# A change to a kernel

A Trainium2 kernel in Tile. Each change is traced through the code before it is run; then its result is given, and at the end why.

## The inputs

From the reference program:

~~~python
D_MODEL = 2048
BATCH = 1
SEQ = 256
DEPTH = 1
D_MIX = D_MODEL
GMLP_WIDTH = D_MIX // 2
GMLP_GROUP = 128
GMLP_HEADS = GMLP_WIDTH // GMLP_GROUP
CHUNK = 128
V_HEAD = 128
MLA_WIDTH = D_MIX - GMLP_WIDTH
MLA_HEADS = MLA_WIDTH // V_HEAD
QK_NOPE = 128
QK_ROPE = 64
Q_RANK = D_MODEL // 4
KV_RANK = D_MODEL // 8
IN_COLS = 2 * GMLP_WIDTH + Q_RANK + KV_RANK + QK_ROPE
D_FF = ((8 * D_MODEL // 3 + 255) // 256) * 256
Q_BLOCK = 128
ROPE_THETA = 10000.0
EPS = 1e-6
N_MOD = 9
kernel_name = "hybrid_gmlp_mla_macaron_adaln_encoder"
_first_inputs = setup_inputs
_narrow_inputs = setup_inputs
~~~

The reference program's inputs, by name, type and shape:

~~~text
x: float32 [1, 256, 2048]
c: float32 [1, 2048]
positions: int32 [1, 256]
w_ada: float32 [1, 2048, 18432]
b_ada: float32 [1, 18432]
ffn1_norm: float32 [1, 2048]
ffn1_w_gate: float32 [1, 2048, 5632]
ffn1_w_up: float32 [1, 2048, 5632]
ffn1_w_down: float32 [1, 5632, 2048]
mix_norm: float32 [1, 2048]
w_in: float32 [1, 2048, 2880]
gmlp_v_norm: float32 [1, 1024]
gmlp_w_s: float32 [1, 8, 128, 128]
gmlp_b_s: float32 [1, 8, 128]
q_lat_norm: float32 [1, 512]
w_uq: float32 [1, 512, 1536]
kv_lat_norm: float32 [1, 256]
w_ukv: float32 [1, 256, 2048]
q_nope_norm: float32 [1, 128]
q_rope_norm: float32 [1, 64]
k_nope_norm: float32 [1, 128]
k_rope_norm: float32 [1, 64]
out_norm_gmlp: float32 [1, 1024]
out_norm_mla: float32 [1, 1024]
w_out: float32 [1, 2048, 2048]
ffn2_norm: float32 [1, 2048]
ffn2_w_gate: float32 [1, 2048, 5632]
ffn2_w_up: float32 [1, 2048, 5632]
ffn2_w_down: float32 [1, 5632, 2048]
final_norm: float32 [1, 2048]
~~~

## The kernel

This version passes the check below. Parts that the changes do not touch are left out, as marked.

~~~python
import math
from contextlib import ExitStack
import concourse.bass as bass
import concourse.tile as tile
from concourse import mybir
from concourse._compat import with_exitstack
F32 = mybir.dt.float32
F32R = mybir.dt.float32r
I32 = mybir.dt.int32
AF = mybir.ActivationFunctionType
ALU = mybir.AluOpType
AX = mybir.AxisListType
PSUM = bass.MemoryType.PSUM
P = 128
D = 2048
T = 256
KT = D // P
FF = 5632
NPG = 22
HALF_PG = 11
FK = 22
GROUPS = (3, 3, 3, 3, 4)
HEADS = 8
EPS = 1e-6
SCALE = (128 + 64) ** -0.5
SH1, SC1, G1, SH2, SC2, G2, SH3, SC3, G3 = range(9)
COLS = {}
_at = 0
for _name, _n in (
    ("b_ada", 144), ("ffn1_norm", 16), ("mix_norm", 16), ("ffn2_norm", 16), ("final_norm", 16),
    ("q_lat_norm", 4), ("kv_lat_norm", 2), ("q_nope_norm", 1), ("k_nope_norm", 1),
    ("out_norm_gmlp", 8), ("out_norm_mla", 8), ("b_s", 8), ("q_rope_norm", 64), ("k_rope_norm", 64),
    ("inv_freq", 64), ("ident", 128), ("c", 16),
):
    COLS[_name] = (_at, _n)
    _at += _n
NCST = _at
def _parts(value, bits, n):
    out = []
    for _ in range(n - 1):
        e = math.floor(math.log2(value))
        q = 2.0 ** (e - bits + 1)
        part = math.floor(value / q) * q
        out.append(part)
        value -= part
    out.append(value)
    return out
TWO_PI_PARTS = _parts(2.0 * math.pi, 11, 4)
@with_exitstack
def encoder_layer(ctx: ExitStack, tc: tile.TileContext, xT, pos, cst, vnorm, w_ada, gu1k, gu1, dn1,
# ... lines 51 to 53 left out
    const = ctx.enter_context(tc.tile_pool(name="const", bufs=1))
    rawp = ctx.enter_context(tc.tile_pool(name="rawp", bufs=5))
    splitp = ctx.enter_context(tc.tile_pool(name="splitp", bufs=3))
    nslot = ctx.enter_context(tc.tile_pool(name="nslot", bufs=1))
    tmp = ctx.enter_context(tc.tile_pool(name="tmp", bufs=2))
    psum = ctx.enter_context(tc.tile_pool(name="psum", bufs=4, space=PSUM))
    h = const.tile([P, KT, T], F32, name="h")
    cs = const.tile([P, NCST], F32, name="cs")
    cb = const.tile([P, D], F32, name="cb")
    mods = const.tile([P, 9, KT], F32, name="mods")
    stats = const.tile([P, 192], F32, name="stats")
    ones_d = const.tile([P, 1], F32, name="ones_d")
    ones_w = const.tile([P, 1], F32, name="ones_w")
    half_m = const.tile([P, 16], F32, name="half_m")
    cosn = const.tile([P, 2, 32], F32, name="cosn")
    sinn = const.tile([P, 2, 32], F32, name="sinn")
    def col(name, a=0, b=None):
        s, n = COLS[name]
        return cs[:, s + a : s + (n if b is None else b)]
    ident = col("ident")
    b_ada = col("b_ada").rearrange("p (m d) -> p m d", m=9)
    sync.dma_start(cs, cst)
    for q in range(4):
        sync.dma_start(h[:, 4 * q : 4 * q + 4], xT[:, 4 * q : 4 * q + 4])
    pool.memset(ones_d, 1.0 / D)
    pool.memset(ones_w, 2.0 / D)
    pool.memset(half_m, -0.5)
    mark = {"stat": 0, "dve": None}
    def stat(n):
        at = mark["stat"]
        mark["stat"] = at + n
        return stats[:, at : at + n]
    def bank(tag, name):
        return psum.tile([P, 512], F32, tag=tag, name=name)
    def mm(out, w, x, start, stop):
        pe.matmul(out, w, x, start=start, stop=stop, skip_group_check=True)
    def mod_col(m, d, pieces=1, pinned=False):
        w = rawp.tile([P, D], F32, tag="raw", name=f"ada{m}_{d}")
        sync.dma_start(w, w_ada[m, d])
        def product():
            acc = mods[:, m, d : d + 1]
            for i in range(pieces):
                sl = slice(i * D // pieces, (i + 1) * D // pieces)
                dve.tensor_tensor_reduce(out=w[:, sl], in0=w[:, sl], in1=cb[:, sl], scale=0.5,
                                         scalar=acc if i else 0.0, op0=ALU.mult, op1=ALU.add, accum_out=acc)
        if pinned:
            with tc.issue_after(mark["dve"].ins):
                product()
        else:
            product()
    def mod_end(m, d0, d1, kind, gain=None):
        v = mods[:, m, d0:d1]
        dve.tensor_tensor(v, v, b_ada[:, m, d0:d1], op=ALU.add)
        if kind == "scale":
            dve.scalar_tensor_tensor(v, v, 1.0, col(gain, d0, d1), op0=ALU.add, op1=ALU.mult)
        elif kind == "gate":
            dve.tensor_scalar(v, v, 0.25, None, op0=ALU.mult)
    plan = []
    for m, kind, gain in ((SC2, "scale", "mix_norm"), (SH2, "shift", None), (G2, "plain", None),
                          (SC3, "scale", "ffn2_norm"), (SH3, "shift", None), (G3, "gate", None)):
        plan += [(m, d, kind, gain) for d in range(KT)]
    def ada(n, pieces=1):
        for _ in range(min(n, len(plan))):
            m, d, kind, gain = plan.pop(0)
            mod_col(m, d, pieces, True)
            if d == KT - 1:
                mod_end(m, 0, KT, kind, gain)
    def split(src, n=D, cut=D // 2):
        raw = rawp.tile([P, D], F32, tag="raw", name="raw")
        sync.dma_start(raw[:, :n], src)
        out = []
        for a, b in ((0, cut), (cut, n)):
            hi = splitp.tile([P, D // 2], F32R, tag="hi", name="whi")[:, : b - a]
            lo = splitp.tile([P, D // 2], F32R, tag="lo", name="wlo")[:, : b - a]
            act.copy(hi, raw[:, a:b])
            mark["dve"] = dve.tensor_tensor(lo, raw[:, a:b], hi.bitcast(F32), op=ALU.subtract)
            out.append((hi, lo))
        return out
    def rstd(ss, n):
        r = stat(n)
        dve.tensor_scalar(ss, ss, EPS, None, op0=ALU.add)
        pool.tensor_tensor(r, ss, half_m[:, :n], op=ALU.pow)
        return r
    class RowNorm:
        def __init__(self, tiles):
            self.acc = tmp.tile([P, T], F32, tag="acc", name="acc")
            self.last = tiles - 1
        def add(self, d, src):
            if d == 0:
                act.activation(self.acc, src, AF.Square)
                return
            sq = tmp.tile([P, T], F32, tag="sq", name="sq")
            act.activation(sq, src, AF.Square)
            if d == self.last:
                self.sq = sq
            else:
                dve.tensor_tensor(self.acc, self.acc, sq, op=ALU.add)
        def done(self, weight):
            ps = bank("aux", "ps_ss")
            for t in range(2):
                tok = slice(t * P, t * P + P)
                mm(ps[:, t : t + 1], self.acc[:, tok], weight, True, False)
                mm(ps[:, t : t + 1], self.sq[:, tok], weight, False, True)
            return spread(ps)
    def spread(ps):
        ss = stat(2)
        dve.tensor_scalar(ss, ps[:, 0:2], EPS, None, op0=ALU.add)
        r = stat(2)
        pool.tensor_tensor(r, ss, half_m[:, :2], op=ALU.pow)
        rb = bank("aux", "ps_rb")
        for t in range(2):
            mm(rb[:, t * P : t * P + P], r[:, t : t + 1].to_broadcast([P, P]), ident, True, True)
        return rb[:, :T]
    def new_n():
        return (nslot.tile([P, KT, T], F32R, tag="nh", name="nh"), nslot.tile([P, KT, T], F32R, tag="nl", name="nl"))
    def make_n(n, rb, d, sh, gs):
        nr = tmp.tile([P, T], F32, tag="nr", name="nr")
        s = mods[:, sh, d : d + 1]
        hi, lo = n[0][:, d], n[1][:, d]
        dve.scalar_tensor_tensor(nr, h[:, d], mods[:, gs, d : d + 1], rb, op0=ALU.mult, op1=ALU.mult)
        act.activation(hi, nr, AF.Identity, bias=s)
        dve.scalar_tensor_tensor(lo, nr, s, hi.bitcast(F32), op0=ALU.add, op1=ALU.subtract)
    def acc_of(banks, f):
        return banks[f // 2][:, (f % 2) * T : (f % 2) * T + T]
    def gu_chunk(w, banks, n, kt0, nk, first, last):
        kts = [range(kt0, kt0 + (nk + 1) // 2), range(kt0 + (nk + 1) // 2, kt0 + nk)]
        for (whi, wlo), ks in zip(w, kts):
            hi, lo = (x.rearrange("p (k f c) -> p k f c", k=len(ks), f=4) for x in (whi, wlo))
            for k, kt in enumerate(ks):
                for f in range(4):
                    o = acc_of(banks, f)
                    mm(o, hi[:, k, f], n[0][:, kt], first and kt == kt0 and f % 2 == 0, False)
                    mm(o, hi[:, k, f], n[1][:, kt], False, False)
            for k, kt in enumerate(ks):
                for f in range(4):
                    mm(acc_of(banks, f), lo[:, k, f], n[0][:, kt], False, last and kt == kt0 + nk - 1)
    def swiglu(ftmp, src, slot):
        g, u = src[:, :T], src[:, T:]
        th = ftmp.tile([P, T], F32, tag="th", name="th")
        s = ftmp.tile([P, T], F32, tag="sg", name="sg")
        a = ftmp.tile([P, T], F32, tag="a", name="a")
        act.activation(th, g, AF.Tanh, scale=0.5)
        dve.scalar_tensor_tensor(s, th, 1.0, g, op0=ALU.add, op1=ALU.mult)
        dve.tensor_tensor(a, s, u, op=ALU.mult)
        act.copy(slot[:, 0], a)
        dve.tensor_tensor(slot[:, 1], a, slot[:, 0].bitcast(F32), op=ALU.subtract)
    def ffn(gu, dn, n, gate, ada_pg, ada_dn, lead, groups, prep, norm, before_down=None):
        with tc.tile_pool(name="actp", bufs=1) as actp, tc.tile_pool(name="ftmp", bufs=2) as ftmp:
            def tag(pg):
                return "acc" if pg % 2 == 0 else "aux"
            def finish(pg, banks, slots):
                for j in range(2):
                    f = pg * 2 + j
                    slot = actp.tile([P, 2, T], F32R, tag=f"a{f % FK}", name=f"s{f}")
                    swiglu(ftmp, banks[j], slot)
                    slots.append(slot)
            def grouped(slots):
                part = {}
                def keep_part(pg, banks):
                    for j in range(2):
                        f = pg * 2 + j
                        part[f] = actp.tile([P, 512], F32, tag=f"a{f % FK}", name=f"p{f}")
                        act.copy(part[f], banks[j])
                banks = [bank(tag(pg), "gu") for pg in range(4) for _ in range(2)]
                for kt in range(GROUPS[0]):
                    scale_n = prep(0, kt)
                    w = split(lead[kt])
                    scale_n()
                    for half in range(2):
                        hi, lo = (x.rearrange("p (f c) -> p f c", f=8) for x in w[half])
                        for f in range(8):
                            o = acc_of(banks, half * 8 + f)
                            mm(o, hi[:, f], n[0][:, kt], kt == 0 and f % 2 == 0, False)
                            mm(o, hi[:, f], n[1][:, kt], False, False)
                        for f in range(8):
                            mm(acc_of(banks, half * 8 + f), lo[:, f], n[0][:, kt], False, kt == GROUPS[0] - 1)
                todo = []
                kt0 = 0
                for kg, nk in enumerate(GROUPS):
                    cuts = [0, nk] if nk <= 4 else [0, (nk + 1) // 2, nk]
                    for pg in range(0 if kg else 4, HALF_PG):
                        todo += [(kg, kt0, pg, a, b) for a, b in zip(cuts, cuts[1:])]
                    kt0 += nk
                def load(kg, kt0, pg, a, b):
                    if a == 0:
                        prep(kg, pg)
                    return split(groups[kg][pg][:, a * 512 : b * 512], (b - a) * 512, (b - a + 1) // 2 * 512)
                w = load(*todo[0])
                for pg in range(4):
                    keep_part(pg, banks[2 * pg : 2 * pg + 2])
                for i, (kg, kt0, pg, a, b) in enumerate(todo):
                    if a == 0:
                        banks = [bank(tag(pg), "gu") for _ in range(2)]
                        if kg:
                            for j in range(2):
                                act.copy(banks[j], part[pg * 2 + j])
                    gu_chunk(w, banks, n, kt0 + a, b - a, kg == 0 and a == 0, b == GROUPS[kg])
                    if i + 1 < len(todo):
                        w = load(*todo[i + 1])
                    if b == GROUPS[kg]:
                        if kg < len(GROUPS) - 1:
                            keep_part(pg, banks)
                        else:
                            finish(pg, banks, slots)
            for half in range(2):
                pgs = range(half * HALF_PG, half * HALF_PG + HALF_PG)
                slots = []
                if lead is not None and half == 0:
                    grouped(slots)
                else:
                    for i, pg in enumerate(pgs):
                        banks = [bank(tag(pg), "gu") for _ in range(2)]
                        for kg in range(4):
                            if half == 0 and pg == 0:
                                prep(kg, pg)
                            w = split(gu[pg - (HALF_PG if lead is not None else 0), kg])
                            if kg < ada_pg[half][i]:
                                ada(1)
                            gu_chunk(w, banks, n, kg * 4, 4, kg == 0, kg == 3)
                        finish(pg, banks, slots)
                for d in range(KT):
                    if half == 0 and before_down:
                        before_down(d)
                    o = bank("acc" if d % 2 else "aux", "dn")[:, :T]
                    for c2 in range(2):
                        w = split(dn[half, d, c2], 11 * P, 6 * P)
                        if c2 < ada_dn[half][d]:
                            ada(1)
                        for part_, k0 in ((0, 0), (1, 6)):
                            hi, lo = (x.rearrange("p (k c) -> p k c", c=P) for x in w[part_])
                            ks = range(6 if part_ == 0 else 5)
                            for k in ks:
# ... lines 286 to 293 left out
    with tc.tile_pool(name="ctmp", bufs=2) as ctmp:
        c = col("c")
        th = ctmp.tile([P, KT], F32, bufs=1, name="thc")
        act.activation(th, c, AF.Tanh, scale=0.5)
# ... lines 298 to 304 left out
        acc = ctmp.tile([P, 4, T], F32, bufs=1, name="accx")
        for q in range(4):
            sq = acc if q == 0 else ctmp.tile([P, 4, T], F32, tag="sqx", name="sqx")
# ... lines 308 to 312 left out
        ps = bank("aux", "ps_x")
# ... lines 314 to 316 left out
        rb = spread(ps)
    def rotary_tables(tmp):
        pi = tmp.tile([P, 2], I32, name="pi")
        pf = tmp.tile([P, 2], F32, name="pf")
# ... lines 321 to 323 left out
        ang = tmp.tile(shp, F32, name="ang")
        kk = tmp.tile(shp, F32, name="kk")
        kh = tmp.tile(shp, F32, name="kh")
        rc = tmp.tile(shp, F32, name="rc")
# ... lines 328 to 331 left out
        big = magic * 2.0 ** 11
        dve.tensor_scalar(kk, ang, 1.0 / (2.0 * math.pi), magic, op0=ALU.mult, op1=ALU.add)
        dve.tensor_scalar(kk, kk, magic, None, op0=ALU.subtract)
        dve.tensor_scalar(kh, kk, big, None, op0=ALU.add)
        dve.tensor_scalar(kh, kh, big, None, op0=ALU.subtract)
        dve.tensor_tensor(kk, kk, kh, op=ALU.subtract)
        for p in TWO_PI_PARTS:
            dve.scalar_tensor_tensor(ang, kh, -p, ang, op0=ALU.mult, op1=ALU.add)
            dve.scalar_tensor_tensor(ang, kk, -p, ang, op0=ALU.mult, op1=ALU.add)
        lim = 3.1415925
        dve.tensor_scalar(rc, ang, math.pi / 2, None, op0=ALU.add)
        dve.tensor_scalar(kk, rc, math.pi, -2.0 * math.pi, op0=ALU.is_gt, op1=ALU.mult)
        dve.tensor_tensor(rc, rc, kk, op=ALU.add)
        dve.tensor_scalar(ang, ang, lim, -lim, op0=ALU.min, op1=ALU.max)
        dve.tensor_scalar(rc, rc, lim, -lim, op0=ALU.min, op1=ALU.max)
        act.activation(sinn, ang, AF.Sin)
        act.activation(cosn, rc, AF.Sin)
    n1 = new_n()
    rb1 = tmp.tile([P, T], F32, tag="sq", name="rb1")
    act.copy(rb1, rb)
    def scale_shift(d):
        mod_end(SC1, d, d + 1, "scale", "ffn1_norm")
        mod_end(SH1, d, d + 1, "shift")
        make_n(n1, rb1, d, SH1, SC1)
    ahead = {}
    at = 0
    for kg, nk in enumerate(GROUPS[:-1]):
        at += nk
        pgs = range(4 if kg == 0 else 0, HALF_PG)
        jobs = [(m, d) for d in range(at, at + GROUPS[kg + 1]) for m in (SC1, SH1)]
        for i, pg in enumerate(pgs):
            ahead[kg, pg] = jobs[i * len(jobs) // len(pgs) : (i + 1) * len(jobs) // len(pgs)]
    lead_in = [True]
    def prep1(kg, pg):
        if lead_in[0]:
            mod_col(SC1, pg)
            mod_col(SH1, pg)
            lead_in[0] = pg < GROUPS[0] - 1
            return lambda: scale_shift(pg)
        for m, d in ahead.get((kg, pg), ()):
            mod_col(m, d)
            if m == SH1:
                scale_shift(d)
    def g1_down(d):
        mod_col(G1, d)
        mod_end(G1, d, d + 1, "gate")
    none = [0] * KT
    norm = RowNorm(KT)
    ffn(gu1, dn1, n1, G1, (none, [3] * 11), (none, [1] * 12 + [0] * 4), gu1k, gu1g, prep1, norm, g1_down)
    rb2 = norm.done(ones_d)
    n2 = new_n()
    with tc.tile_pool(name="mix", bufs=1) as mix, tc.tile_pool(name="mtmp", bufs=1) as mtmp:
        u = mix.tile([P, 2, 1024], F32, name="u")
        vg = mix.tile([P, 2, 1024], F32, name="vg")
        cqT = mix.tile([P, 2, 4, T], F32R, tag="cm", name="cqT")
        ckvT = mix.tile([P, 2, 2, T], F32R, name="ckvT")
        kpeT = mix.tile([P, T], F32, name="kpeT")
        kT = mix.tile([P, 8, T], F32, name="kT")
        vat = mix.tile([P, 2, 1024], F32, name="vat")
        def pair(tag, name, n=512):
            return [bank(tag, name)[:, :n] for _ in range(2)]
        def a_form(w, banks, lhs, kts, first, last):
            per = len(kts) // 2
            for half in range(2):
                hi, lo = (x.rearrange("p (k c) -> p k c", k=per) for x in w[half])
                ks = kts[half * per : half * per + per]
                for i, kt in enumerate(ks):
                    for t in range(2):
                        tok = slice(t * P, t * P + P)
                        mm(banks[t], lhs[0][:, kt, tok], hi[:, i], first and half == 0 and i == 0, False)
                        mm(banks[t], lhs[1][:, kt, tok], hi[:, i], False, False)
                for i, kt in enumerate(ks):
                    for t in range(2):
                        mm(banks[t], lhs[0][:, kt, t * P : t * P + P], lo[:, i], False,
                           last and half == 1 and i == per - 1)
        def proj(i, kg, banks, n_ada, prep=False):
            if prep:
                for d in range(kg * 4, kg * 4 + 4):
                    make_n(n2, rb2, d, SH2, SC2)
            w = split(win_a[i, kg])
            ada(n_ada)
            a_form(w, banks, n2, list(range(kg * 4, kg * 4 + 4)), kg == 0, kg == 3)
        def sumsq(src, acc, n):
            junk = mtmp.tile([P, 512], F32, tag="junk", bufs=2, name="junk")
            act.activation(junk[:, : src.shape[-1]], src, AF.Square, scale=1.0 / math.sqrt(n), accum_out=acc)
        def transpose_split(src, kts, dst, gain):
            for k0 in range(0, kts, 2):
                ps = bank("aux", "tp")
                for k in range(k0, k0 + 2):
                    for t in range(2):
                        o = (k - k0) * T + t * P
                        pe.transpose(ps[:, o : o + P], src[:, t, k * P : k * P + P], ident)
                for k in range(k0, k0 + 2):
                    s = ps[:, (k - k0) * T : (k - k0) * T + T]
                    g = col(gain, k, k + 1)
                    act.activation(dst[0][:, k], s, AF.Identity, scale=g)
                    dve.scalar_tensor_tensor(dst[1][:, k], s, g, dst[0][:, k].bitcast(F32), op0=ALU.mult,
                                             op1=ALU.subtract)
        def rotate(dst, x, heads):
            shp = [P, 2, heads, 32]
            ca, sa = cosn.unsqueeze(2).to_broadcast(shp), sinn.unsqueeze(2).to_broadcast(shp)
            x1, x2 = x[:, :, :, :32], x[:, :, :, 32:]
            p1, p2, p3, p4 = (mtmp.tile(shp, F32, tag=f"p{i}", name=f"p{i}") for i in range(4))
            dve.tensor_tensor(p1, x1, ca, op=ALU.mult)
            dve.tensor_tensor(p2, x2, sa, op=ALU.mult)
            dve.tensor_tensor(p3, x1, sa, op=ALU.mult)
            dve.tensor_tensor(p4, x2, ca, op=ALU.mult)
            dve.tensor_tensor(dst[:, :, :, :32], p1, p2, op=ALU.subtract)
            dve.tensor_tensor(dst[:, :, :, 32:], p3, p4, op=ALU.add)
        banks = pair("acc", "cq")
        for kg in range(4):
            proj(0, kg, banks, 0, True)
        with tc.tile_pool(name="rtmp", bufs=1) as rtmp:
            rotary_tables(rtmp)
        cq = mix.tile([P, 2, 512], F32, tag="g", bufs=2, name="cq")
        ss = stat(2)
        for t in range(2):
            sumsq(banks[t], ss[:, t : t + 1], 512)
        r = rstd(ss, 2)
        for t in range(2):
            act.activation(cq[:, t], banks[t], AF.Identity, scale=r[:, t : t + 1])
        banks = pair("acc", "ckv", 320)
        for kg in range(4):
            w = split(win_b[kg], 1280, 640)
            ada(1)
            a_form(w, banks, n2, list(range(kg * 4, kg * 4 + 4)), kg == 0, kg == 3)
        transpose_split(cq, 4, (cqT[:, 0], cqT[:, 1]), "q_lat_norm")
        ckv = mix.tile([P, 2, 512], F32, tag="g", bufs=2, name="ckv")
        kpd = ckv[:, :, 384:512].rearrange("p t (a b) -> p t a b", a=2)
        ss = stat(4)
        for t in range(2):
            sumsq(banks[t][:, :256], ss[:, t : t + 1], 256)
            sumsq(banks[t][:, 256:], ss[:, 2 + t : 3 + t], 64)
        r = rstd(ss, 4)
        for t in range(2):
            act.activation(ckv[:, t, :256], banks[t][:, :256], AF.Identity, scale=r[:, t : t + 1])
            dve.scalar_tensor_tensor(ckv[:, t, 256:320], banks[t][:, 256:], r[:, 2 + t : 3 + t], col("k_rope_norm"),
                                     op0=ALU.mult, op1=ALU.mult)
        rotate(kpd[:, :, 0:1], ckv[:, :, 256:320].unsqueeze(2), 1)
        dve.tensor_copy(kpd[:, :, 1], kpd[:, :, 0])
        vn = mix.tile([P, 1024], F32, tag="pp", bufs=2, name="vn")
        wsT = mix.tile([P, 8, P], F32, tag="pp", bufs=2, name="wsT")
        ssv = stat(4)
        def gelu_v(i, banks):
            for t in range(2):
                v = vg[:, t, i * 512 : i * 512 + 512]
                act.activation(v, banks[t], AF.Gelu_apprx_tanh)
                sumsq(v, ssv[:, 2 * i + t : 2 * i + t + 1], 1024)
        def gelu_u(i, banks):
            for t in range(2):
                act.activation(u[:, t, i * 512 : i * 512 + 512], banks[t], AF.Gelu_apprx_tanh)
        banks = pair("acc", "v0")
        for kg in range(4):
            proj(1, kg, banks, 1 if kg < 3 else 0)
            if kg == 1:
                ps = bank("aux", "tpk")
                for t in range(2):
                    pe.transpose(ps[:, t * P : t * P + P], kpd[:, t].rearrange("p a b -> p (a b)"), ident)
                act.copy(kpeT, ps[:, :T])
                transpose_split(ckv, 2, (ckvT[:, 0], ckvT[:, 1]), "kv_lat_norm")
        gelu_v(0, banks)
        sync.dma_start(vn, vnorm)
        sync.dma_start(wsT, w_sT)
        def kv_proj(w, g, name):
            banks = pair("aux", name)
            cols = slice(g * 512, g * 512 + 512)
            for i in range(2):
                for t in range(2):
                    tok = slice(t * P, t * P + P)
                    mm(banks[t], ckvT[:, 0, i, tok], w[i][0][:, cols], i == 0, False)
                    mm(banks[t], ckvT[:, 1, i, tok], w[i][0][:, cols], False, False)
            for i in range(2):
                for t in range(2):
                    mm(banks[t], ckvT[:, 0, i, t * P : t * P + P], w[i][1][:, cols], False, i == 1)
            return banks
        def k_group(w, g):
            banks = kv_proj(w, g, "kproj")
            kn = mix.tile([P, 2, 512], F32, tag="g", bufs=2, name="kn")
            ss = stat(8)
            for t in range(2):
                for hd in range(4):
                    sumsq(banks[t][:, hd * P : hd * P + P], ss[:, t * 4 + hd : t * 4 + hd + 1], 128)
            r = rstd(ss, 8)
            for t in range(2):
                dve.tensor_tensor(kn[:, t].rearrange("p (a b) -> p a b", a=4),
                                  banks[t].rearrange("p (a b) -> p a b", a=4),
                                  r[:, t * 4 : t * 4 + 4].unsqueeze(2).to_broadcast([P, 4, P]), op=ALU.mult)
            return kn
        def k_flip(kn, g):
            for h0 in range(0, 4, 2):
                ps = bank("aux", "tpkn")
                for hd in range(2):
                    for t in range(2):
                        o = hd * T + t * P
                        pe.transpose(ps[:, o : o + P], kn[:, t, (h0 + hd) * P : (h0 + hd) * P + P], ident)
                act.activation(kT[:, g * 4 + h0 : g * 4 + h0 + 2].rearrange("p a b -> p (a b)"), ps, AF.Identity,
                               scale=col("k_nope_norm"))
        def v_group(w, g):
            banks = kv_proj(w, g, "vproj")
            for t in range(2):
                act.copy(vat[:, t, g * 512 : g * 512 + 512], banks[t])
        def q_group(g, tag="aux"):
            banks = pair(tag, "qproj", 384)
            w = split(wuq[g], 1536, 768)
            a_form(w, banks, (cqT[:, 0], cqT[:, 1]), [0, 1, 2, 3], True, True)
            qn = mix.tile([P, 2, 512], F32, tag="g", bufs=2, name="qn")
            ss = stat(8)
            for t in range(2):
                for j in range(2):
                    sumsq(banks[t][:, j * P : j * P + P], ss[:, t * 4 + j : t * 4 + j + 1], 128)
                    sumsq(banks[t][:, 256 + j * 64 : 320 + j * 64], ss[:, t * 4 + 2 + j : t * 4 + 3 + j], 64)
            r = rstd(ss, 8)
            for t in range(2):
                for j in range(2):
                    act.activation(qn[:, t, j * P : j * P + P], banks[t][:, j * P : j * P + P], AF.Identity,
                                   scale=r[:, t * 4 + j : t * 4 + j + 1])
                    dve.scalar_tensor_tensor(qn[:, t, 256 + j * 64 : 320 + j * 64],
                                             banks[t][:, 256 + j * 64 : 320 + j * 64],
                                             r[:, t * 4 + 2 + j : t * 4 + 3 + j], col("q_rope_norm"),
                                             op0=ALU.mult, op1=ALU.mult)
            rotate(qn[:, :, 384:512].rearrange("p t (a b) -> p t a b", a=2),
                   qn[:, :, 256:384].rearrange("p t (a b) -> p t a b", a=2), 2)
            return qn
        def q_flip(qn):
            ps = bank("aux", "tpq")
            for j in range(2):
                for t in range(2):
                    o = j * T + t * P
                    pe.transpose(ps[:, o : o + P], qn[:, t, j * P : j * P + P], ident)
            qT = mix.tile([P, 2, T], F32, tag="qT", bufs=2, name="qT")
            act.activation(qT.rearrange("p a b -> p (a b)"), ps, AF.Identity, scale=col("q_nope_norm"))
            ps = bank("aux", "tpr")
            for t in range(2):
                pe.transpose(ps[:, t * P : t * P + P], qn[:, t, 384:512], ident)
            qrT = mix.tile([P, T], F32, tag="qrT", bufs=2, name="qrT")
            act.copy(qrT, ps[:, :T])
            return qT, qrT
        banks = pair("acc", "v1")
        proj(2, 0, banks, 1)
        proj(2, 1, banks, 1)
        w = split(wukv[0])
        kn0 = k_group(w, 0)
        proj(2, 2, banks, 0)
        k_flip(kn0, 0)
        kn1 = k_group(w, 1)
        proj(2, 3, banks, 1)
        gelu_v(1, banks)
        k_flip(kn1, 1)
        w = split(wukv[1])
        v_group(w, 0)
        dve.tensor_tensor(ssv[:, 0:2], ssv[:, 0:2], ssv[:, 2:4], op=ALU.add)
        r = rstd(ssv[:, 0:2], 2)
        for t in range(2):
            dve.scalar_tensor_tensor(vg[:, t], vg[:, t], r[:, t : t + 1], vn, op0=ALU.mult, op1=ALU.mult)
        v_group(w, 1)
        banks = pair("acc", "u0")
        for kg in range(4):
            proj(3, kg, banks, 1 if kg < 3 else 0)
            if kg == 0:
                qs = [q_group(0)]
        gelu_u(0, banks)
        ssA = stat(4)
        def gate(i):
            for t in range(2):
                sl = slice(i * 512, i * 512 + 512)
                dve.tensor_tensor(u[:, t, sl], u[:, t, sl], vg[:, t, sl], op=ALU.mult)
                sumsq(u[:, t, sl], ssA[:, 2 * i + t : 2 * i + t + 1], 1024)
        def rstd2(ss):
            dve.tensor_tensor(ss[:, 0:2], ss[:, 0:2], ss[:, 2:4], op=ALU.add)
            return rstd(ss[:, 0:2], 2)
        for hg in range(2):
            for t in range(2):
                ps = bank("aux", "spat")
                for j in range(4):
                    hd = hg * 4 + j
                    mm(ps[:, j * P : j * P + P], wsT[:, hd], vg[:, t, hd * P : hd * P + P], True, True)
                for j in range(4):
                    hd = hg * 4 + j
                    act.activation(vg[:, t, hd * P : hd * P + P], ps[:, j * P : j * P + P], AF.Identity,
                                   bias=col("b_s", hd, hd + 1))
        gate(0)
        banks = pair("acc", "u1")
        qT = []
        for kg in range(4):
            proj(4, kg, banks, 1 if kg < 3 else 0)
            if kg == 0:
                qT.append(q_flip(qs[0]))
                qs.append(q_group(1))
            if kg == 2:
                qT.append(q_flip(qs[1]))
        gelu_u(1, banks)
        mA = None
        def a_rows():
            rA = rstd2(ssA)
            for i in range(2):
                for t in range(2):
                    sl = slice(i * 512, i * 512 + 512)
                    dve.tensor_scalar(u[:, t, sl], u[:, t, sl], rA[:, t : t + 1], None, op0=ALU.mult)
        def a_flip():
            mA = nslot.tile([P, KT, T], F32R, tag="nl", name="mA")
            transpose_split(u, 8, (mA[:, :8], mA[:, 8:]), "out_norm_gmlp")
            return mA
        mT = mix.tile([P, 8, T], F32, tag="cm", name="mT")
        norm_m = RowNorm(8)
        def head(g, j):
            hd = g * 2 + j
            rows = slice(64 * j, 64 * j + 64)
            qt, qrt = qT[g]
            sc = bank("aux", "sc")
            for t in range(2):
                o = sc[:, t * T : t * T + T]
                mm(o, qt[:, j, t * P : t * P + P], kT[:, hd], True, False)
                mm(o, qrt[rows, t * P : t * P + P], kpeT[rows], False, True)
            mx, sm, rs = stat(2), stat(2), stat(2)
            dve.tensor_reduce(mx, sc.rearrange("p (a b) -> p a b", a=2), axis=AX.X, op=ALU.max)
            dve.tensor_scalar(mx, mx, -SCALE, None, op0=ALU.mult)
            pp = mix.tile([P, 2, 2, T], F32, tag="pp", bufs=2, name="pp")
            for t in range(2):
                act.activation(pp[:, 0, t], sc[:, t * T : t * T + T], AF.Exp, bias=mx[:, t : t + 1], scale=SCALE,
                               accum_out=sm[:, t : t + 1])
            dve.reciprocal(rs, sm)
            for t in range(2):
                act.activation(pp[:, 0, t], pp[:, 0, t], AF.Identity, scale=rs[:, t : t + 1])
            ps = bank("aux", "tpp")
            for kh in range(2):
                for t in range(2):
                    o = kh * T + t * P
                    pe.transpose(ps[:, o : o + P], pp[:, 0, t, kh * P : kh * P + P], ident)
            act.copy(pp[:, 1].rearrange("p a b -> p (a b)"), ps)
            av = bank("aux", "av")[:, :T]
            for kh in range(2):
                mm(av, vat[:, kh, hd * P : hd * P + P], pp[:, 1, kh], kh == 0, kh == 1)
            act.copy(mT[:, hd], av)
            norm_m.add(hd, mT[:, hd])
        def out_pair(part, dp, m, after=None, n_ada=0):
            w = split(wout[part, dp])
            ada(n_ada, 2)
            for e in range(2):
                d = dp * 2 + e
                hi, lo = (x.rearrange("p (k c) -> p k c", k=8) for x in w[e])
                o = bank("acc", "wo")[:, :T]
                for k in range(8):
                    mm(o, hi[:, k], m[:, k], k == 0, False)
                    mm(o, hi[:, k], m[:, 8 + k], False, False)
                for k in range(8):
                    mm(o, lo[:, k], m[:, k], False, k == 7)
                dve.scalar_tensor_tensor(h[:, d], o, mods[:, G2, d : d + 1], h[:, d], op0=ALU.mult, op1=ALU.add)
                if after:
                    after(d, h[:, d])
        gate(1)
        a_rows()
        qs.append(q_group(2, "acc"))
        mA = a_flip()
        head(0, 0)
        qs.append(q_group(3, "acc"))
        head(0, 1)
        out_pair(0, 0, mA, None, 1)
        qT.append(q_flip(qs[2]))
        head(1, 0)
        out_pair(0, 1, mA, None, 2)
        qT.append(q_flip(qs[3]))
        head(1, 1)
        out_pair(0, 2, mA, None, 2)
        head(2, 0)
        out_pair(0, 3, mA, None, 2)
        head(2, 1)
        out_pair(0, 4, mA, None, 2)
        head(3, 0)
        out_pair(0, 5, mA, None, 2)
        head(3, 1)
        out_pair(0, 6, mA, None, 2)
        rbm = norm_m.done(ones_w)
        mM = nslot.tile([P, KT, T], F32R, tag="nh", name="mM")
        for k in range(8):
            hr = tmp.tile([P, T], F32, tag="nr", name="hr")
            g = col("out_norm_mla", k, k + 1)
            dve.tensor_tensor(hr, rbm, mT[:, k], op=ALU.mult)
            act.activation(mM[:, k], hr, AF.Identity, scale=g)
            dve.scalar_tensor_tensor(mM[:, 8 + k], hr, g, mM[:, k].bitcast(F32), op0=ALU.mult, op1=ALU.subtract)
        out_pair(0, 7, mA, None, 1)
        norm = RowNorm(KT)
        for dp in range(8):
            out_pair(1, dp, mM, norm.add, 1 if dp < 5 else 0)
        ada(len(plan) - KT)
    rb3 = norm.done(ones_d)
    n3 = new_n()
    def prep3(kg, pg):
        for d in range(kg * 4, kg * 4 + 4):
            make_n(n3, rb3, d, SH3, SC3)
    norm = RowNorm(KT)
    ffn(gu2, dn2, n3, G3, ([0] + [2] * 8 + [0] * 2, none), (none, none), None, None, prep3, norm)
    rb = norm.done(ones_d)
    with tc.tile_pool(name="fin", bufs=1) as fin:
        o = fin.tile([P, KT, T], F32, name="o")
        rbs = fin.tile([P, T], F32, name="rbs")
        by_pool = (2, 5, 8, 11, 14)
        for d in by_pool:
            act.activation(h[:, d], h[:, d], AF.Identity, scale=col("final_norm", d, d + 1))
        act.copy(rbs, rb)
        for d in range(KT):
            if d in by_pool:
                pool.tensor_tensor(o[:, d], h[:, d], rbs, op=ALU.mult)
            else:
                dve.scalar_tensor_tensor(o[:, d], h[:, d], col("final_norm", d, d + 1), rb, op0=ALU.mult, op1=ALU.mult)
            if d % 2:
                sync.dma_start(outT[:, d - 1 : d + 1], o[:, d - 1 : d + 1])
# ... lines 738 to 741 left out
    def columns(v, n):
        return v.reshape(n, P).T
    def rows(v):
        return np.broadcast_to(v.reshape(1, -1), (P, v.size))
    def gate_up(g, u):
        w = np.stack([g.reshape(4, 4, P, NPG, 2, P), u.reshape(4, 4, P, NPG, 2, P)], axis=5)
        return keep(w.transpose(3, 0, 2, 1, 4, 5, 6).reshape(NPG, 4, P, D))
    def down(w):
        return keep(w.reshape(2, 2, 11, P, KT, P).transpose(0, 4, 1, 3, 2, 5).reshape(2, KT, 2, P, 11 * P))
# ... lines 751 to 768 left out
    gu1 = gate_up(a["ffn1_w_gate"][0], a["ffn1_w_up"][0])
    k_major = gu1[:HALF_PG].reshape(HALF_PG, 4, P, 4, 512).transpose(1, 3, 0, 2, 4).reshape(KT, HALF_PG, P, 512)
    gu1k = keep(k_major[: GROUPS[0], :4].transpose(0, 2, 1, 3).reshape(GROUPS[0], P, D))
    starts = np.cumsum((0,) + GROUPS)
    gu1g = {
        f"gu1_{g}": keep(k_major[starts[g] : starts[g + 1]].transpose(1, 2, 0, 3).reshape(HALF_PG, P, GROUPS[g] * 512))
        for g in range(len(GROUPS))
    }
# ... lines 777 to 795 left out
def kernel(**inputs):
# ... lines 797 to 803 left out
    for name, a in _layout(inputs).items():
        arrays[f"in_{name}_dram"] = a
        args.append(nc.dram_tensor(f"in_{name}_dram", a.shape, _mybir.dt.from_np(a.dtype), kind="ExternalInput").ap())
    out = nc.dram_tensor("out_0_dram", (P, KT, T), F32, kind="ExternalOutput").ap()
# ... lines 808 to 813 left out
~~~

## The check

Each version is built for the chip and then run in the instruction-level simulator with its race detector on. The run must end, and the outputs must be finite and agree with the reference within bounds. A version can fail by a data race, a semaphore race, a deadlock, NaN or inf, wrong values, a read of memory that it has not written, or a refusal by the build. The simulator fills memory that was never written with NaN and refuses most reads of bytes that still belong to an earlier tile. Tile gives a tile its slot at its first write; tiles of one tag take their slots in the order in which the code first writes them, while other ready work may be reordered; a deadlock over slots is found when the kernel is built. The race detector takes semaphore waits and drains, with what follows from them, as order. Queue order serves between TensorE's matmuls and transposes, except in the row-tile case below; on another engine it does not order a compute instruction's write after an earlier compute instruction's read, whatever the distance. It also counts as data races, when nothing orders them, two engines on one PSUM bank and 32-partition quadrant, reads included; two matmuls from different row tiles of one tiling mode into one bank and quadrant; and two Pool instructions in which different Q7 cores both read or both write the same 16 partitions, the cores being counted from each operand's start partition. A wait on an engine's compute instruction covers its earlier compute instructions. Most reads of SBUF or PSUM bytes last written under another tensor's name are refused, padding included.

## Change 1, to the kernel above

~~~diff
--- before.py
+++ after.py
@@ -20,6 +20,7 @@
 HALF_PG = 11
 FK = 22
 GROUPS = (3, 3, 3, 3, 4)
+EARLY = 8
 HEADS = 8
 EPS = 1e-6
 SCALE = (128 + 64) ** -0.5
@@ -78,7 +79,7 @@
     pool.memset(ones_d, 1.0 / D)
     pool.memset(ones_w, 2.0 / D)
     pool.memset(half_m, -0.5)
-    mark = {"stat": 0, "dve": None}
+    mark = {"stat": 0, "dve": None, "act": None}
     def stat(n):
         at = mark["stat"]
         mark["stat"] = at + n
@@ -109,15 +110,16 @@
         elif kind == "gate":
             dve.tensor_scalar(v, v, 0.25, None, op0=ALU.mult)
     plan = []
-    for m, kind, gain in ((SC2, "scale", "mix_norm"), (SH2, "shift", None), (G2, "plain", None),
-                          (SC3, "scale", "ffn2_norm"), (SH3, "shift", None), (G3, "gate", None)):
-        plan += [(m, d, kind, gain) for d in range(KT)]
+    for m, kind, gain, d0, d1 in ((SC2, "scale", "mix_norm", 0, KT), (SH2, "shift", None, 0, KT),
+                                  (G2, "plain", None, 0, KT), (SC3, "scale", "ffn2_norm", 0, EARLY),
+                                  (SH3, "shift", None, 0, EARLY), (G3, "gate", None, 0, KT)):
+        plan += [(m, d, (m, d0, d1, kind, gain) if d == d1 - 1 else None) for d in range(d0, d1)]
     def ada(n, pieces=1):
         for _ in range(min(n, len(plan))):
-            m, d, kind, gain = plan.pop(0)
+            m, d, end = plan.pop(0)
             mod_col(m, d, pieces, True)
-            if d == KT - 1:
-                mod_end(m, 0, KT, kind, gain)
+            if end:
+                mod_end(*end)
     def split(src, n=D, cut=D // 2):
         raw = rawp.tile([P, D], F32, tag="raw", name="raw")
         sync.dma_start(raw[:, :n], src)
@@ -125,7 +127,7 @@
         for a, b in ((0, cut), (cut, n)):
             hi = splitp.tile([P, D // 2], F32R, tag="hi", name="whi")[:, : b - a]
             lo = splitp.tile([P, D // 2], F32R, tag="lo", name="wlo")[:, : b - a]
-            act.copy(hi, raw[:, a:b])
+            mark["act"] = act.copy(hi, raw[:, a:b])
             mark["dve"] = dve.tensor_tensor(lo, raw[:, a:b], hi.bitcast(F32), op=ALU.subtract)
             out.append((hi, lo))
         return out
@@ -207,13 +209,31 @@
                     slot = actp.tile([P, 2, T], F32R, tag=f"a{f % FK}", name=f"s{f}")
                     swiglu(ftmp, banks[j], slot)
                     slots.append(slot)
+            def keep_part(part, pg, banks):
+                for j in range(2):
+                    f = pg * 2 + j
+                    part[f] = actp.tile([P, 512], F32, tag=f"a{f % FK}", name=f"p{f}")
+                    act.copy(part[f], banks[j])
+            def take_part(part, pg, banks):
+                for j in range(2):
+                    act.copy(banks[j], part[pg * 2 + j])
+            def in_two_passes(slots):
+                part = {}
+                for kgs in (range(EARLY // 4), range(EARLY // 4, 4)):
+                    for pg in range(HALF_PG):
+                        banks = [bank(tag(pg), "gu") for _ in range(2)]
+                        for kg in kgs:
+                            prep(kg, pg)
+                            w = split(gu[pg, kg])
+                            if kg and kg == kgs[0]:
+                                take_part(part, pg, banks)
+                            gu_chunk(w, banks, n, kg * 4, 4, kg == 0, kg == 3)
+                        if kgs[0]:
+                            finish(pg, banks, slots)
+                        else:
+                            keep_part(part, pg, banks)
             def grouped(slots):
                 part = {}
-                def keep_part(pg, banks):
-                    for j in range(2):
-                        f = pg * 2 + j
-                        part[f] = actp.tile([P, 512], F32, tag=f"a{f % FK}", name=f"p{f}")
-                        act.copy(part[f], banks[j])
                 banks = [bank(tag(pg), "gu") for pg in range(4) for _ in range(2)]
                 for kt in range(GROUPS[0]):
                     scale_n = prep(0, kt)
@@ -240,32 +260,29 @@
                     return split(groups[kg][pg][:, a * 512 : b * 512], (b - a) * 512, (b - a + 1) // 2 * 512)
                 w = load(*todo[0])
                 for pg in range(4):
-                    keep_part(pg, banks[2 * pg : 2 * pg + 2])
+                    keep_part(part, pg, banks[2 * pg : 2 * pg + 2])
                 for i, (kg, kt0, pg, a, b) in enumerate(todo):
                     if a == 0:
                         banks = [bank(tag(pg), "gu") for _ in range(2)]
                         if kg:
-                            for j in range(2):
-                                act.copy(banks[j], part[pg * 2 + j])
+                            take_part(part, pg, banks)
                     gu_chunk(w, banks, n, kt0 + a, b - a, kg == 0 and a == 0, b == GROUPS[kg])
                     if i + 1 < len(todo):
                         w = load(*todo[i + 1])
                     if b == GROUPS[kg]:
                         if kg < len(GROUPS) - 1:
-                            keep_part(pg, banks)
+                            keep_part(part, pg, banks)
                         else:
                             finish(pg, banks, slots)
             for half in range(2):
                 pgs = range(half * HALF_PG, half * HALF_PG + HALF_PG)
                 slots = []
-                if lead is not None and half == 0:
-                    grouped(slots)
+                if half == 0:
+                    (grouped if lead is not None else in_two_passes)(slots)
                 else:
                     for i, pg in enumerate(pgs):
                         banks = [bank(tag(pg), "gu") for _ in range(2)]
                         for kg in range(4):
-                            if half == 0 and pg == 0:
-                                prep(kg, pg)
                             w = split(gu[pg - (HALF_PG if lead is not None else 0), kg])
                             if kg < ada_pg[half][i]:
                                 ada(1)
@@ -344,8 +361,9 @@
         dve.tensor_tensor(rc, rc, kk, op=ALU.add)
         dve.tensor_scalar(ang, ang, lim, -lim, op0=ALU.min, op1=ALU.max)
         dve.tensor_scalar(rc, rc, lim, -lim, op0=ALU.min, op1=ALU.max)
-        act.activation(sinn, ang, AF.Sin)
-        act.activation(cosn, rc, AF.Sin)
+        with tc.issue_after(mark["act"].ins):
+            act.activation(sinn, ang, AF.Sin)
+            act.activation(cosn, rc, AF.Sin)
     n1 = new_n()
     rb1 = tmp.tile([P, T], F32, tag="sq", name="rb1")
     act.copy(rb1, rb)
@@ -373,7 +391,7 @@
             if m == SH1:
                 scale_shift(d)
     def g1_down(d):
-        mod_col(G1, d)
+        mod_col(G1, d, 1, True)
         mod_end(G1, d, d + 1, "gate")
     none = [0] * KT
     norm = RowNorm(KT)
@@ -685,21 +703,21 @@
         head(0, 0)
         qs.append(q_group(3, "acc"))
         head(0, 1)
-        out_pair(0, 0, mA, None, 1)
+        out_pair(0, 0, mA, None, 0)
         qT.append(q_flip(qs[2]))
         head(1, 0)
-        out_pair(0, 1, mA, None, 2)
+        out_pair(0, 1, mA, None, 0)
         qT.append(q_flip(qs[3]))
         head(1, 1)
-        out_pair(0, 2, mA, None, 2)
+        out_pair(0, 2, mA, None, 1)
         head(2, 0)
-        out_pair(0, 3, mA, None, 2)
+        out_pair(0, 3, mA, None, 1)
         head(2, 1)
-        out_pair(0, 4, mA, None, 2)
+        out_pair(0, 4, mA, None, 1)
         head(3, 0)
-        out_pair(0, 5, mA, None, 2)
+        out_pair(0, 5, mA, None, 0)
         head(3, 1)
-        out_pair(0, 6, mA, None, 2)
+        out_pair(0, 6, mA, None, 0)
         rbm = norm_m.done(ones_w)
         mM = nslot.tile([P, KT, T], F32R, tag="nh", name="mM")
         for k in range(8):
@@ -708,18 +726,31 @@
             dve.tensor_tensor(hr, rbm, mT[:, k], op=ALU.mult)
             act.activation(mM[:, k], hr, AF.Identity, scale=g)
             dve.scalar_tensor_tensor(mM[:, 8 + k], hr, g, mM[:, k].bitcast(F32), op0=ALU.mult, op1=ALU.subtract)
-        out_pair(0, 7, mA, None, 1)
+        out_pair(0, 7, mA, None, 0)
         norm = RowNorm(KT)
         for dp in range(8):
-            out_pair(1, dp, mM, norm.add, 1 if dp < 5 else 0)
+            out_pair(1, dp, mM, norm.add, 0)
         ada(len(plan) - KT)
     rb3 = norm.done(ones_d)
     n3 = new_n()
+    rb3s = tmp.tile([P, T], F32, tag="acc", name="rb3s")
+    act.copy(rb3s, rb3)
+    jobs3 = [(m, d) for d in range(EARLY, KT) for m in (SC3, SH3)]
     def prep3(kg, pg):
-        for d in range(kg * 4, kg * 4 + 4):
-            make_n(n3, rb3, d, SH3, SC3)
+        if pg == 0 and kg < EARLY // 4:
+            for d in range(kg * 4, kg * 4 + 4):
+                make_n(n3, rb3, d, SH3, SC3)
+        elif kg < EARLY // 4 and jobs3 and (pg * EARLY // 4 + kg) % 4:
+            m, d = jobs3.pop(0)
+            mod_col(m, d, 1, True)
+            if m == SH3:
+                mod_end(SC3, d, d + 1, "scale", "ffn2_norm")
+                mod_end(SH3, d, d + 1, "shift")
+                make_n(n3, rb3s, d, SH3, SC3)
+        elif kg >= EARLY // 4:
+            ada(1)
     norm = RowNorm(KT)
-    ffn(gu2, dn2, n3, G3, ([0] + [2] * 8 + [0] * 2, none), (none, none), None, None, prep3, norm)
+    ffn(gu2, dn2, n3, G3, (none, none), (none, none), None, None, prep3, norm)
     rb = norm.done(ones_d)
     with tc.tile_pool(name="fin", bufs=1) as fin:
         o = fin.tile([P, KT, T], F32, name="o")
~~~

### Trace

1. Hunks in order.
   - `EARLY = 8` is a new constant.
   - `mark` gains `"act"`, which `split` sets from `act.copy(hi, ...)`.
   - `plan` entries become `(m, d, end)`. SC3 and SH3 cover only d 0..7, and `ada` calls `mod_end(*end)`.
   - `keep_part` and `take_part` move out of `grouped` and take `part` as an argument (tags `a0..a21`, PSUM tags `acc`/`aux`).
   - `in_two_passes` is new: half 0 of the second FFN runs kg 0..1 for all pg, parks partial sums, then runs kg 2..3.
   - The two `Sin` activations go under `issue_after(mark["act"].ins)`.
   - `g1_down` pins its product.
   - The `out_pair` ada counts shrink.
   - `rb3s` is new (tmp tag `acc`), and so is `jobs3`. `prep3` is rewritten, and the ada lists of the second `ffn` become `none`.

2. Plan arithmetic. The length is 16+16+16+8+8+16 = 80. In the first FFN, half 1 takes 3 per pg over 11 pgs (33) plus 12 in the down part, so 45. SC2 and SH2 need 32, so both are complete before `n2`. The mix takes 4 (win_b), 3 (proj 1), 3 (proj 2: 1,1,0,1), 3 (proj 3) and 3 (proj 4), reaching 61. `out_pair` then takes 1+1+1, reaching 64. That is 48 for SC2/SH2/G2 plus 8+8 for SC3/SH3. `ada(len(plan) - KT)` is `ada(0)`, leaving G3's 16. The `end` tuple `(m, d0, d1, kind, gain)` matches `mod_end(m, d0, d1, kind, gain=None)`. SC3 and SH3 for d 0..7 are therefore finished before `prep3`.

3. G3. In pass two, `prep(kg, pg)` with kg 2 and 3 reaches `ada(1)` 22 times. Sixteen calls drain G3, and the sixteenth (pg 7, kg 3) runs `mod_end(G3, 0, 16, "gate")`. The down part uses G3 only after that. The count suffices.

4. `mark["act"]`. Is it set before `rotary_tables`? The call follows four `proj(0, ...)`, each with a `split`, so it holds a ScalarE copy issued earlier in program order. The `Sin` calls are on the same engine, so the edge points backward and makes no cycle. `g1_down` is called before the down `split`, but the gate/up part already set `mark["dve"]`. Nothing fails here.

5. `rb3s` in tmp tag `acc`, two slots. First writes in order: the first FFN's accumulator, `norm_m`'s, the out-projection `norm`'s, `rb3s`, the second FFN's accumulator. When `rb3s` is written, `norm_m.done` has already been issued, so its slot can be released. The last accumulator is first written in the down part and needs the out-projection's slot, which `rb3 = norm.done(ones_d)` finished reading. `rb3s` is a [128, 256] fp32 copy from PSUM by ScalarE, which may read PSUM. No slot cycle appears.

6. `rb3` itself sits in an `aux` bank. At pg 0 the gate/up banks have tag `acc`, and `make_n(n3, rb3, ...)` for d 0..7 occurs at pg 0 only. At pg 1 two `aux` banks are needed out of four, and `rb3` holds one at most. The slots are sufficient.

7. Parked sums. `keep_part` writes `p{f}` [128, 512] fp32, 2048 bytes, under tag `a{f}`. In pass two `take_part` reads it, and `finish` writes `s{f}` ([128, 2, 256], also 2048 bytes) under the same tag afterwards. With one slot per tag, the later first write waits for a reader already issued. This closes.

8. Seeded accumulation. `take_part` copies into PSUM by ScalarE and the matmuls then run with `start=False`. The Trainium skill's page on PSUM says that engine writes leave the written-bits alone, so adding requires bits left set by an earlier matmul. A gate/up bank has all 512 columns set: f even starts and clears the bank, f odd fills columns 256..511. `wo` banks, by contrast, end with only columns 0..255 set. Pass one makes 12 `acc` and 10 `aux` allocations over four slots each, so a rotating pool covers every bank first. Which free slot the pool picks is not printed; this remains a possible source of wrong values, not a certain one. Pass one also ends with `last` False (kg == 3 never holds); the same page says `last_mm` has no observable effect.

9. Who writes `n3[:, d]` for d 8..15? Only `prep3`'s middle branch, from `jobs3`. `range(8, 16)` times two gives 16 jobs, ordered (SC3,8),(SH3,8),...,(SC3,15),(SH3,15). Does the branch fire 16 times? `pg * EARLY // 4 + kg` is 2·pg + kg.
   - pg 0: the first branch takes both calls.
   - pg 1: values 2, 3; both fire.
   - pg 2: 4 is skipped, 5 fires.
   - pg 3: 6, 7 fire.
   - pg 4: 8 skipped, 9 fires.
   - pg 5: 10, 11 fire.
   - pg 6: 12 skipped, 13 fires.
   - pg 7: 14, 15 fire.
   - pg 8: 16 skipped, 17 fires.
   - pg 9: 18, 19 fire.
   - pg 10: 20 skipped, 21 fires.

   Odd pgs give 10 and even pgs from 2 to 10 give 5, a total of 15.

10. The fifteenth pop is (SC3, 15). (SH3, 15) stays in the list. Could pass two pick it up? There kg is 2 or 3, so `kg < EARLY // 4` is false in both of the first branches and only `ada(1)` runs. `plan` holds SH3 only to d 7. No later line touches `jobs3`. Thus `make_n(n3, rb3s, 15, SH3, SC3)` never runs, and neither `n3[0][:, 15]` nor `n3[1][:, 15]` is ever written.

11. First reader. Pass two, pg 0, kg 3 calls `gu_chunk(w, banks, n, 12, 4, False, True)`. The k ranges are 12..13 and 14..15, so `mm(o, hi[:, k, f], n[0][:, kt], ...)` with kt 15 reads the absent column block. `nslot` has one slot per tag: `nh` last held `mM`, whose `mM[:, 8 + k]` for k 7 wrote block 15. `nl` last held `mA`, whose `mA[:, 8:]` wrote its block 15. The `n3` tiles own the slots through their d 0..14 writes, while block 15 still carries bytes of the earlier tiles. Half 1 would read the same block again.

12. Order for d 8..14, checked briefly: the fourteenth pop, at pg 10's predecessor (pg 9, kg 1), makes d 14, long before pass two. Each `make_n` there follows both `mod_end` calls. Only block 15 is missing.

13. Weighing. The unwritten block 15 is certain on every schedule and needs no assumption about the pool. The written-bit question in step 8 is only possible, and would surface as numbers at the end. No slot deadlock or illegal operand was found that would stop the build earlier. The forecast is a refused read in the second FFN, at the kt 15 matmuls of pass two: the bytes of `n3` there still belong to `mM` and `mA`.

Verdict before the run: it reads memory that it has not written, or goes out of bounds (chance of passing: 3 in 100).

### Result

The version read memory that it had not written, or went out of bounds.

~~~text
RuntimeError: Attempt to read data for sbuf tensor nh_12424 (id: 1646) accessed memory that's potentially conflicting with
  - mM_11775 (line 722, id: 1576)
~~~

## Trying a fix

Steps 9 to 11 found this fault: nh_12424 (id 1646) is `n3[0]`, and mM_11775 (id 1576, line 722) is the earlier tile of tag `nh`, whose bytes remain in block 15. Pass one must supply a sixteenth firing; `% 5` skips only 5, 10, 15 and 20.

~~~diff
--- before.py
+++ after.py
@@ -741,5 +741,5 @@
             for d in range(kg * 4, kg * 4 + 4):
                 make_n(n3, rb3, d, SH3, SC3)
-        elif kg < EARLY // 4 and jobs3 and (pg * EARLY // 4 + kg) % 4:
+        elif kg < EARLY // 4 and jobs3 and (pg * EARLY // 4 + kg) % 5:
             m, d = jobs3.pop(0)
             mod_col(m, d, 1, True)
~~~

The twenty calls carry the values 2 to 21; four are multiples of 5, so sixteen fire. The last, at pg 10 and kg 1, pops (SH3, 15) and writes block 15 of both `n3` tiles before pass two reads it. The main remaining risk is step 8: a seeded bank whose written-bits are partly clear would give wrong values. Rotation over the four slots of each tag makes that unlikely. Chance of passing: 82 in 100.

The patched version passed the check.

The pass confirms that sixteen firings leave no block of `n3` unwritten before it is read. It does not show which PSUM slots the pool chose, so step 8's doubt is answered only by the values having agreed, and the patched version was not run on a chip.

The patch cures the fault and gives up nothing of the change. Its count still rests on the modulus: other values of `EARLY` or `KT` would need a recount.

## Why change 1 failed

The deciding rule comes from the check's text: most reads of bytes that still belong to an earlier tile are refused, the matmul's read here among them, so each block of a tile that such a read covers needs its own write before its first reader.

Before the change, `prep3` looped over `range(kg * 4, kg * 4 + 4)` for kg 0 to 3 at pg 0, which made all 16 blocks.

By the code a chip would multiply stale data into the second FFN: wrong values, not run.

The trace in hindsight. Steps 9 to 11 decided it, and they hold. Of the two earlier tiles that step 13 expected, the run names only `mM`; the read of `mA`'s bytes through `n3[1]` follows from the code.

Step 3's use of G3 in the down part rests on left-out lines. Step 8's doubt rests on an unseen slot choice, which the failing result does not settle. The patched version keeps the `take_part` seeding, and its values agreed with the reference in a simulator that follows the written-bits of PSUM.

To carry over. When a change spreads the writes of a tile's blocks over loop trips by a modulus, count the trips that fire against the jobs queued, and check that each block is written before its first reader.
